# A change to a kernel

A Trainium2 kernel in raw Bass. Each change is traced through the code before it is run; then its result is given, and at the end why.

## The inputs

From the reference program:

~~~python
D_MODEL = 1024
BATCH = 1
SEQ = 1024
DEPTH = 1
CHUNK = 64
D_MIX = D_MODEL
HEAD_DIM = 64
D_A = D_MIX // 2
D_B = D_MIX - D_A
N_HEADS_A = D_A // HEAD_DIM
N_HEADS_B = D_B // HEAD_DIM
N_IDX_HEADS = 16
IDX_DIM = 64
TOPK_MAX = 256
ROPE_THETA = 500000.0
ROT_DIM = HEAD_DIM // 4
IDX_ROT_DIM = IDX_DIM // 4
RET_THETA = 10000.0
Q_BLOCK = 128
N_GROUPS = 4
EXPERTS_PER_GROUP = 8
N_EXPERTS = N_GROUPS * EXPERTS_PER_GROUP
TOP_K_FINE = 2
D_EXPERT = D_MODEL // 2
MOE_BLOCK = 128
EPS = 1e-6
SPLITS = (D_A, D_A, D_A, N_IDX_HEADS * IDX_DIM, IDX_DIM, N_IDX_HEADS, D_B, D_B, D_B, D_B)
D_IN = sum(SPLITS)
kernel_name = 'hybrid_dsa_retention_hmoe_block'
_drawn_inputs = setup_inputs
def setup_inputs(seed: int = 0) -> dict:
    key = jax.random.key(seed)
    ks = jax.random.split(key, 16)
    nrm = jax.random.normal
    D = D_MODEL
    x = nrm(ks[0], (BATCH, SEQ, D), jnp.float32)
    c = nrm(ks[1], (BATCH, D), jnp.float32)
    offs = jax.random.randint(ks[2], (BATCH, 1), 0, 4096)
    positions = (offs + jnp.arange(SEQ)[None, :]).astype(jnp.int32)
    w_ada = nrm(ks[3], (DEPTH, D, 6 * D), jnp.float32) * (0.5 * D ** -0.5)
    b_ada = 0.01 * nrm(ks[4], (DEPTH, 6 * D), jnp.float32)
    g_norm_mix = 1.0 + 0.01 * nrm(ks[5], (DEPTH, D), jnp.float32)
    w_in = nrm(ks[6], (DEPTH, D, D_IN), jnp.float32) * D ** -0.5
    w_o = nrm(ks[7], (DEPTH, D_MIX, D), jnp.float32) * D_MIX ** -0.5
    g_norm_ffn = 1.0 + 0.01 * nrm(ks[8], (DEPTH, D), jnp.float32)
    w_router_group = nrm(ks[9], (DEPTH, D, N_GROUPS), jnp.float32) * D ** -0.5
    w_router_expert = nrm(ks[10], (DEPTH, N_GROUPS, D, EXPERTS_PER_GROUP), jnp.float32) * D ** -0.5
    w_up = nrm(ks[11], (DEPTH, N_EXPERTS, D, D_EXPERT), jnp.float32) * D ** -0.5
    w_gate = nrm(ks[12], (DEPTH, N_EXPERTS, D, D_EXPERT), jnp.float32) * D ** -0.5
    w_down = nrm(ks[13], (DEPTH, N_EXPERTS, D_EXPERT, D), jnp.float32) * D_EXPERT ** -0.5
    g_norm_final = 1.0 + 0.01 * nrm(ks[14], (D,), jnp.float32)
    return {'x': x, 'c': c, 'positions': positions, 'w_ada': w_ada, 'b_ada': b_ada,
            'g_norm_mix': g_norm_mix, 'w_in': w_in, 'w_o': w_o, 'g_norm_ffn': g_norm_ffn,
            'w_router_group': w_router_group, 'w_router_expert': w_router_expert,
            'w_up': w_up, 'w_gate': w_gate, 'w_down': w_down, 'g_norm_final': g_norm_final}
def setup_inputs(seed=0):
    import zlib
    import numpy as np
    out = dict(_drawn_inputs(seed))
    spreads = {}
    factors = {'g_norm_mix': 3.696, 'g_norm_ffn': 3.459, 'g_norm_final': 5.791}
    for name, (base, spread) in spreads.items():
        noise = np.random.default_rng([zlib.crc32(name.encode()), seed]).standard_normal(out[name].shape)
        drawn = base * np.exp(spread * noise) if base else spread * noise
        out[name] = jnp.asarray(drawn.astype(out[name].dtype))
    for name, factor in factors.items():
        out[name] = (out[name] * factor).astype(out[name].dtype)
    return out
~~~

## The kernel

This version passes the check below. Parts that the changes do not touch are left out, as marked.

~~~python
from contextlib import ExitStack
import numpy as np
import concourse.bass as bass
from concourse import mybir
F32 = mybir.dt.float32
F32R = mybir.dt.float32r
I32 = mybir.dt.int32
ALU = mybir.AluOpType
ACT = mybir.ActivationFunctionType
X_AXIS = mybir.AxisListType.X
P = 128
D = 1024
S = 1024
T = S // P
KD = D // P
HD = 64
# ... lines 17 to 21 left out
NE = NG * EPG
FE = 512
KF = FE // P
EPS = 1e-6
D_IN = 4688
MAX_ITEMS = 2 * S // P + NE
HALF = KD * FE // 2
TBL = MAX_ITEMS + 2
# ... lines 30 to 32 left out
B_SPEND = (6.0, 5.0, 6.0)
MIX_SPEND = 5.0
HEADS_SPEND = (2.4, 3.2, 0, 0, 0, 0, 0, 0)
# ... lines 36 to 41 stand in the diff
PI_LO = float(np.float32(TWO_PI - PI_HI - PI_MID))
PI_IN = 3.1415925
CHUNKS_A = (("qi0", 1536, 512), ("qi1", 2048, 512), ("kiwi", 2560, 80), ("qa", 0, 512),
# ... lines 45 to 51 left out
def constant_table():
    p = np.arange(P)
    parts = {}
    parts["ident"] = np.eye(P)
    parts["before"] = (p[:, None] < p[None, :])
    parts["causal"] = (p[None, :] >= p[:, None])
    inv_a = np.float32(500000.0) ** (-np.arange(8, dtype=np.float32) / np.float32(8))
    inv_b = np.float32(10000.0) ** (-np.arange(32, dtype=np.float32) / np.float32(32))
    parts["invf"] = np.tile(np.concatenate([inv_a, inv_b])[None], (P, 1))
    lg = np.log1p(-np.exp2(-5.0 - np.arange(HB)))
    parts["kfac"] = np.exp(-(p[:, None] + 1.0) * lg[None]) * HD ** -0.5
    parts["xi"] = np.exp((p[:, None] + 1.0) * lg[None])
    parts["carry"] = np.tile(np.repeat(np.exp(P * lg), HD)[None], (P, 1))
    parts["unseen"] = np.tile(np.where(p < HD, 1.0, 0.0)[:, None], (1, HD))
# ... lines 66 to 72 stand in the diff
        off += a.shape[1]
    return np.ascontiguousarray(np.concatenate([np.asarray(a, np.float32) for a in parts.values()], 1)), at
CONST, CONST_AT = constant_table()
class Own:
    def __init__(self, engine, step):
        self.engine, self.step, self.count = engine, step, {}
        self.last = None
    def go(self, instruction, sem=None):
        sem = sem or self.step
        instruction.then_inc(sem, 1)
        self.count[sem.name] = self.count.get(sem.name, 0) + 1
        self.last = (sem, self.count[sem.name])
    def wait(self):
        self.engine.wait_ge(*self.last)
    def __call__(self, instruction, sem=None):
        self.go(instruction, sem)
        self.wait()
def block_kernel(nc, x, ccol, pos, w_ada, b_cols, b_gt1, b_sc2, b_sh2, b_gt2, g_cols, g_ffn, g_final, w_in, w_o, w_router,
                 w_up, w_gate, w_down, const, out):
    ctx = ExitStack()
    with ctx:
        def sb(name, shape, dt=F32):
            return ctx.enter_context(nc.sbuf_tensor(name, shape, dt))
        def sem(name):
            return ctx.enter_context(nc.semaphore(name))
        def sems(name, n):
            return [sem(f"{name}{i}") for i in range(n)]
        q_dram = nc.dram_tensor("q_dram", (P, 4, S), F32).ap()
# ... lines 101 to 107 stand in the diff
        BIG = sb_before("BIG", [P, 24576])
        hT = BIG[:, 0:8192].rearrange("p (k s) -> p k s", k=KD)
        ring = [BIG[:, 8192 + 4096 * i:8192 + 4096 * (i + 1)].rearrange("p (k c) -> p k c", k=KD) for i in range(2)]
        qiT = BIG[:, 16384:24576].rearrange("p (j s) -> p j s", j=8)
        ada_slot = [BIG[:, 8192:16384].rearrange("p (k c) -> p k c", k=KD),
                    BIG[:, 16384:24576].rearrange("p (k c) -> p k c", k=KD)]
        ada_late = [BIG[:, a:a + 4096].rearrange("p (k c) -> p k c", k=KD) for a in (0, 4096, 20480)]
        wb = [ring[0], ring[1],
              BIG[:, 16384:20480].rearrange("p (k c) -> p k c", k=KD),
              BIG[:, 20480:24576].rearrange("p (k c) -> p k c", k=KD)]
        wo = BIG[:, 8192:16384].rearrange("p (k c) -> p k c", k=KD)
# ... lines 119 to 125 left out
        raw = sb("raw", [P, 6, HALF])
        whi = sb("whi", [P, 4, HALF], F32R)
        wlo = sb("wlo", [P, 4, HALF], F32R)
        gt2 = sb("gt2", [P, D])[:, :]
        hhi = sb("hhi", [P, KF, P], F32R)
        hlo = sb("hlo", [P, KF, P], F32R)
        sb("spare", [P, 4096])
        xhi = sb("xhi", [P, 2, KD, P], F32R)
        xlo = sb("xlo", [P, 2, KD, P], F32R)
        sb("spare2", [P, ACC_ALL - 4096])
        cst = sb("cst", [P, CONST.shape[1]])
        ones = sb("ones", [P, P])
        WK = sb("WK", [P, 10000])
        late_sum = [BIG[:, a:a + 512] for a in (17408, 17920)] + [WK[:, 512 * m:512 * m + 512] for m in range(4)]
        def c(name):
            a, b = CONST_AT[name]
            return cst[:, a:b]
        ident = c("ident")
        cc = sb("cc", [P, KD])
        bc = sb("bc", [P, 2, KD])
        gc = sb("gc", [P, KD])
        mod = sb("mod", [P, 2, KD])
        posi = sb("posi", [P, T], I32)
# ... lines 149 to 155 stand in the diff
        cosT, sinT, nsinT = tab[:, 0], tab[:, 1], tab[:, 2]
        def work(spec):
            out_, off = {}, 0
            for name, shape in spec:
                n = int(np.prod(shape))
                v = WK[:, off:off + n]
                if len(shape) == 2:
                    v = v.rearrange("p (a b) -> p a b", a=shape[0])
                elif len(shape) == 3:
                    v = v.rearrange("p (a b c) -> p a b c", a=shape[0], b=shape[1])
                out_[name] = v
                off += n
            assert off <= 10000, off
            return out_
        W0 = work([("sq", (D,)), ("mac", (2, D)), ("dg", (512,)), ("ang", (T, 40)), ("k", (T, 40)), ("r", (T, 40)), ("c", (T, 40))])
        WA = work([("tmp", (3, 512)), ("s1", (128,)), ("s2", (128,)), ("trq", (2, 512)), ("R", (3, 1024))])
        WB = work([("qA", (2, 512)), ("kA", (2, 512)), ("qB", (512,)), ("kB", (512,)), ("v", (2, 512)),
                   ("g", (2, 512)), ("qBD", (4, 2, P)), ("kT", (4, P)), ("st", (4, P)),
                   ("y", (2, 512)), ("sq", (512,))])
        WB["S"] = KV[:, 8192:9216].rearrange("p (h n) -> p h n", h=HB)
        Wk = KV[:, 9216:10240]
        m8 = sb("m8", [P, 8])[:, :]
        WC = work([("sums", (4, 512)), ("S", (3, 1024)), ("PT", (2, 512)),
                   ("y", (512,)), ("yb", (512,)), ("yT", (8, P)), ("bias01", (256,)), ("wr", (8 * 36,)),
                   ("sq", (D,))])
# ... lines 181 to 186 left out
        WC["h2T"] = WC["yT"]
        WR = work([("e1", (T, NE)), ("e2", (T, NE)), ("A", (T, NE)), ("pre", (T, NE)), ("V", (T, NE)),
                   ("tmp", (T, NE)), ("f", (T, 8)), ("f2", (T, 8)), ("o1", (T, 8)), ("o2", (T, 8)),
# ... lines 190 to 209 stand in the diff
        f_ms = [small[:, 55 + s:56 + s] for s in range(2)]
        f_rs = [small[:, 57 + s:58 + s] for s in range(2)]
        PS = ctx.enter_context(nc.psum_tensor("PS", [P, 8, 512], F32))
# ... lines 213 to 219 left out
        G = Signals()
# ... lines 221 to 232 left out
        LATE = (("gt1", 2), ("sc2", 4), ("sh2", 3), ("gt2", 5))
        LATE_SLOT = (0, 1, 2, 0, 2, 0, 2, 0)
# ... lines 235 to 237 left out
        def tile(t):
            return slice(P * t, P * (t + 1))
# ... lines 240 to 268 left out
        TAIL = 2
        GATE, DOWN, UP = (0, 1), (2, 3), (4, 5)
        def place(i, s, q):
            if s == TAIL:
                return 6 * i + (q - 4), q
            if isinstance(i, int) and i == 0:
                return (q, q) if q in GATE else (q - 2, q - 2)
            return 6 * i + (q - 2), (2 + 6 * s + q) % 4
        def known(i, below):
            return isinstance(i, int) and i < below
        PEELED = 3
        MOST_ROUNDS = (MAX_ITEMS - PEELED - 1) // 2
# ... lines 281 to 287 left out
        def count(rounds):
            return 2 * rounds + PEELED + 1
        block = ctx.enter_context(nc.Block())
        @block.sync
        def _(sp):
# ... lines 293 to 295 left out
            for t in range(T):
                sp.dma_start(xall[:, t, :], x_v[t]).then_inc(G(f"ld_x{t}"), 16)
            for s, part in enumerate((1, 0)):
                for h in range(2):
                    sp.dma_start(ada_slot[s][:, 4 * h:4 * h + 4], wada_v[:, part, 4 * h:4 * h + 4])\
                        .then_inc(G(f"slot{2 * s + h}"), 16)
# ... lines 302 to 336 left out
            for i in range(T):
# ... lines 338 to 340 left out
                if i >= 1:
                    sp.wait_ge(G("c_ytr"), i)
                sp.dma_start(WC["yb"], yb_dram[tile(i), :]).then_inc(G("ld_yb"), 16)
                if i >= 1:
                    sp.wait_ge(G("c_x1"), i)
                    sp.dma_start(x1_dram[tile(i - 1), :], WC["x"]).then_inc(G("st_x1"), 16)
# ... lines 347 to 350 left out
                    sp.dma_start(xn_dram[tile(i - 1), :], WC["sq"]).then_inc(G("st_xn"), 16)
                    sp.wait_ge(G("st_x1"), 16 * i)
# ... lines 353 to 358 left out
            sp.dma_start(gt2, b_gt2).then_inc(G("ld_gt2"), 16)
            sp.wait_ge(G("c_x1"), T)
            sp.dma_start(x1_dram[tile(T - 1), :], WC["x"]).then_inc(G("st_x1"), 16)
            sp.wait_ge(G("c_xn"), T)
            sp.dma_start(xn_dram[tile(T - 1), :], WC["sq"]).then_inc(G("st_xn"), 16)
            sp.wait_ge(G("st_x1"), 16 * T)
            sp.wait_ge(G("r_items"), 1)
            sp.wait_ge(G("b7_ready"), len(uses7))
            rounds = nc.sync.value_load(items[0:1, 63:64], min_val=1, max_val=MOST_ROUNDS)
            def half(item, i, s, q):
                expert = nc.sync.value_load(items[0:1, item:item + 1] if isinstance(item, int) else
                                            items[0:1, bass.ds(item, 1)], min_val=0, max_val=NE - 1)
                src = (wg_v, wd_v, wu_v)[q // 2][bass.ds(expert, 1)].squeeze(0)
                h = q % 2
                if q in DOWN:
# ... lines 374 to 376 left out
                if not known(i, 1) and not (known(i, 2) and q in DOWN):
                    sp.wait_ge(G("m_lo"), place(i - 1, 0, q)[0] + 1)
                sp.dma_start(dst, src).then_inc(G(f"ld_e{q}"), 16)
            def step(i, s, last):
                for q in GATE:
                    half(i, i, s, q)
                if not known(i, 1):
                    for q in DOWN:
                        half(i - 1, i, s, q)
                for q in UP:
                    half(i, i, s, q)
# ... lines 388 to 416 stand in the diff
            own(tt(small[:, 8:16], small[:, 0:8], expo[:, :], ALU.pow), G("pool_rstd"))
            for t in range(T):
# ... lines 419 to 425 left out
            def b_root(t):
                pool.wait_ge(G("b_ms"), t + 1)
                own(tt(small[:, 40:48], small[:, 32:40], expo[:, :], ALU.pow), G("b_rs"))
            for t in range(T):
# ... lines 430 to 435 left out
                own(tt(k3, k3, c("kfac").unsqueeze(2).to_broadcast([P, HB, HD]), ALU.mult), G("b_kr"))
                if t >= 1:
                    b_root(t - 1)
            def load_late(m):
                n, h = divmod(m, 2)
                slot = LATE_SLOT[m]
                if slot in LATE_SLOT[:m]:
                    pool.wait_ge(G("late_sum"), max(k for k in range(m) if LATE_SLOT[k] == slot) + 1)
                pool.dma_start(ada_late[slot], wada_v[:, LATE[n][1], :, 512 * h:512 * h + 512])\
                    .then_inc(G(f"ld_late{slot}"), 16)
# ... lines 446 to 453 left out
            for kind, n in order:
                for m in {("late", 0): (3, 4), ("mix", 0): (5,), ("late", 1): (6,), ("late", 2): (7,)}.get((kind, n), ()):
                    load_late(m)
# ... lines 457 to 475 stand in the diff
                    if not known(i, 1):
                        pool.wait_ge(G("m_xtr"), i)
# ... lines 478 to 503 stand in the diff
            own = Own(act, G("act_step"))
            A = nc.scalar.activation
            for t in range(T):
                act.wait_ge(G(f"ld_x{t}"), 16)
                own(A(W0["sq"], xall[:, t, :], ACT.Square, accum_out=small[:, 16 + t:17 + t]), G("act_sq"))
# ... lines 509 to 511 left out
            own.go(A(flat(sinT), flat(W0["r"]), ACT.Sin))
            own.go(A(flat(nsinT), flat(W0["r"]), ACT.Sin, scale=-1.0))
            own(A(flat(cosT), flat(W0["c"]), ACT.Sin), G("rope_tab"))
            for t in range(T):
                act.wait_ge(G("xt_ready"), t + 1)
# ... lines 517 to 529 stand in the diff
                act.wait_ge(G("a_proj"), u + 1)
                if name == "va":
# ... lines 532 to 536 left out
                        act.wait_ge(G("a_tr"), m - 2)
                    dst = WA["tmp"][:, m % 3, 0:w]
# ... lines 539 to 546 stand in the diff
                act.wait_ge(G("sc_ready"), u + 1)
                if u >= 3:
                    act.wait_ge(G("sc_acc"), u - 2)
                own.go(A(WA["R"][:, u % 3, 0:K], PS[:, b:b + 2, :].rearrange("p b c -> p (b c)")[:, 0:K], ACT.Relu),
# ... lines 551 to 553 left out
            def b_evacuate(t):
# ... lines 555 to 558 left out
                own.go(A(WB["qBD"][0:64, :, 0, :], pq[0:64], ACT.Copy))
                own.go(A(WB["qBD"][64:128, :, 1, :], pq[64:128], ACT.Copy), G("b_qbd"))
                act.wait_ge(G("b_trk"), t + 1)
                own.go(A(WB["kT"], PS[:, 5, :].rearrange("p (j n) -> p j n", j=4), ACT.Copy), G("b_kT"))
            act.wait_ge(G("sc_acc"), NU)
            for t in range(T):
# ... lines 565 to 568 left out
                own.go(A(WB["v"][:, t % 2], PS[:, 2, :], ACT.Copy), G("b_v"))
                act.wait_ge(G("b_proj"), 4 * t + 4)
                own.go(A(WB["g"][:, t % 2], PS[:, 3, :], ACT.Silu), G("b_g"))
# ... lines 572 to 575 left out
            for kind, i in order:
                if kind == "heads":
                    i, lo, hi = i
                    K = cols_of(i)
                    for h in range(lo, hi + 1):
                        u = HA * i + h
                        if h < hi:
                            act.wait_ge(G("c_soft"), u + 1)
                            S_ = WC["S"][:, u % 3, 0:K]
                            own.go(A(S_, S_, ACT.Exp, bias=nmax[:, u % 4:u % 4 + 1], scale=-1.0,
                                     accum_out=ssum[:, i % 2, h:h + 1]), G("c_exp"))
                        if h > lo:
                            for g in range(groups(i)):
# ... lines 589 to 593 left out
                                own.go(A(WC["PT"][:, n % 2, 0:w], PS[:, 4 + n % 2, 0:w], ACT.Copy), G("c_pt"))
                if kind == "mix":
                    act.wait_ge(G("c_ytr"), i + 1)
                    own.go(A(WC["yT"], PS[:, 4:6, :].rearrange("p b (k n) -> p (b k) n", k=4), ACT.Copy), G("c_yT"))
                if kind == "norm":
# ... lines 599 to 602 left out
                    own.go(A(WC["sq"], WC["x"], ACT.Square, accum_out=small[:, 52:53]), G("c_sq"))
                if kind == "route":
                    act.wait_ge(G("c_htr"), i + 1)
                    own.go(A(WC["h2T"], PS[:, 4:6, :].rearrange("p b (k n) -> p (b k) n", k=4), ACT.Copy), G("c_h2"))
            act.wait_ge(G("r_arg"), 1)
            own.go(A(flat(WR["cg"]), flat(WR["cg"]), ACT.Exp))
            own(A(WR["e2x"], WR["e2x"], ACT.Exp), G("r_exp"))
            act.wait_ge(G("r_done"), 1)
            rounds = nc.scalar.value_load(items[0:1, 63:64], min_val=1, max_val=MOST_ROUNDS)
            def high(i, s, q):
                n, slot = place(i, s, q)
                act.wait_ge(G(f"ld_e{q}"), 16 * i + 16 if q not in DOWN else 16 * i)
                if not (isinstance(n, int) and n < 4):
                    act.wait_ge(G("m_used"), n - 3)
                nc.scalar.activation(whi[:, slot], raw[:, q], ACT.Copy).then_inc(G("m_hi"), 1)
            def high_rows(i, s):
# ... lines 619 to 633 stand in the diff
                    .then_inc(G("m_hhi"), 1)
            def step(i, s, last):
                if not known(i, 1):
                    high_hidden(i - 1)
                high(i, s, UP[0])
                act.wait_ge(G("m_used"), place(i, s, GATE[1])[0] + 1)
                if not known(i, 1):
                    act.wait_ge(G("m_h"), i)
                nc.scalar.activation(WM["hs"], PS[:, 2, :], ACT.Silu).then_inc(G("m_silu"), 1)
                high(i, s, UP[1])
# ... lines 644 to 655 stand in the diff
            for q in GATE:
# ... lines 657 to 678 stand in the diff
            V = nc.vector
            def own_columns(bank, scratch, at, h, signal):
                s3 = scratch.rearrange("p (k n) -> p k n", k=4)
                own(V.tensor_tensor(s3, PS[:, bank, :].rearrange("p (k n) -> p k n", k=4),
                                    ident.unsqueeze(1).to_broadcast([P, 4, P]), ALU.mult), signal)
# ... lines 684 to 688 left out
            own(V.tensor_tensor(W0["ang"], posf[:, :].unsqueeze(2).to_broadcast([P, T, 40]),
                                c("invf").unsqueeze(1).to_broadcast([P, T, 40]), ALU.mult))
# ... lines 691 to 700 left out
            own(V.tensor_scalar(small[:, 0:8], small[:, 16:24], 1.0 / D, EPS, ALU.mult, ALU.add), G("dve_ms"))
            dve.wait_ge(G("pool_rstd"), 1)
            for t in range(T):
                own.go(V.tensor_scalar(xall[:, t, :], xall[:, t, :], small[:, 8 + t:9 + t], None, ALU.mult),
                       G("xn_ready"))
            for n in range(2 * KD):
                s, k = divmod(n, KD)
                mac = W0["mac"][:, s]
                if n % 4 == 0:
                    dve.wait_ge(G(f"slot{n // 4}"), 16)
# ... lines 711 to 779 left out
            own.wait()
# ... lines 781 to 806 left out
            def late_sums(parts):
                for m in parts:
                    slot = LATE_SLOT[m]
                    w_, total = ada_late[slot], late_sum[m % 6]
                    dve.wait_ge(G(f"ld_late{slot}"), 16 * LATE_SLOT[:m + 1].count(slot))
# ... lines 812 to 843 left out
            own.wait()
# ... lines 845 to 868 left out
                    own.go(V.tensor_tensor(WB["S"][:, 4 * half:4 * half + 4],
                                           PS[:, 6 + half, :].rearrange("p (h n) -> p h n", h=4),
                                           c("causal").unsqueeze(1).to_broadcast([P, 4, P]), ALU.mult),
                           G("b_sm") if half else None)
# ... lines 873 to 913 left out
            def negated_logits(u):
# ... lines 915 to 922 left out
                own.go(V.tensor_tensor_reduce(
                    out=WC["S"][:, u % 3, 0:K], in0=PS[:, b:b + 2, :].rearrange("p b c -> p (b c)")[:, 0:K],
                    in1=bias, scale=-HD ** -0.5, scalar=3.0e38, op0=ALU.add, op1=ALU.min,
                    accum_out=nmax[:, u % 4:u % 4 + 1]), G("c_soft"))
            negated_logits(0)
            negated_logits(1)
            for kind, i in order:
# ... lines 930 to 939 left out
                if kind == "late":
                    row = LATE[i][0]
# ... lines 942 to 953 left out
                if kind == "rows":
# ... lines 955 to 957 left out
                    if i >= 1:
                        dve.wait_ge(G("c_ytr"), i)
# ... lines 960 to 972 left out
                        own(V.tensor_tensor(WC["sq"][:, part], PS[:, 7, :], WC["gt1"][:, part], ALU.mult),
                            G("b7_free"))
# ... lines 975 to 981 left out
                    own(V.scalar_tensor_tensor(WC["sq"], WC["x"], small[:, 49:50], WC["sc2"], ALU.mult, ALU.mult))
                    own(V.tensor_tensor(WC["sq"], WC["sq"], WC["sh2"], ALU.add), G("c_xn"))
# ... lines 984 to 986 left out
            dve.wait_ge(G("st_x1"), 16 * T)
# ... lines 988 to 1014 left out
            for e, o in (("e1", "o1"), ("e2", "o2")):
                own(V.tensor_tensor(WR[e].rearrange("p t (g e) -> p t g e", g=NG),
                                    WR["G"].unsqueeze(3).to_broadcast([P, T, NG, EPG]),
                                    WR[o].unsqueeze(2).to_broadcast([P, T, NG, EPG]), ALU.mult))
            own(V.tensor_tensor(WR["A"], WR["e1"], WR["e2"], ALU.add))
            own(V.memset(WR["pre"][:, 0], 0.0))
            for t in range(1, T):
                own(V.tensor_tensor(WR["pre"][:, t], WR["pre"][:, t - 1], WR["A"][:, t - 1], ALU.add))
            own(V.tensor_tensor(WR["cnt"], WR["pre"][:, T - 1], WR["A"][:, T - 1], ALU.add), G("r_dve"))
# ... lines 1024 to 1028 left out
            for k in range(1, T):
                own(V.scalar_tensor_tensor(nb, WR["cnt"], float(P * k), nb, ALU.is_gt, ALU.add))
            own(V.tensor_copy(ends[:, 0], nb))
            for n, step in enumerate((1, 2, 4, 8, 16)):
# ... lines 1033 to 1036 left out
            it2 = WR["it"][0:1, 0:MAX_ITEMS * NE].rearrange("p (i e) -> p i e", i=MAX_ITEMS)
            own(V.tensor_tensor(it2, end[0:1].unsqueeze(1).to_broadcast([1, MAX_ITEMS, NE]),
                                c("iota")[0:1, 0:MAX_ITEMS].unsqueeze(2).to_broadcast([1, MAX_ITEMS, NE]),
                                ALU.is_le))
            own(V.tensor_reduce(WR["ef"][0:1, 0:MAX_ITEMS], it2, X_AXIS, ALU.add))
            own(V.tensor_scalar(WR["ef"][0:1, 0:MAX_ITEMS], WR["ef"][0:1, 0:MAX_ITEMS], float(NE - 1), None,
                                ALU.min))
            own(V.tensor_scalar(WR["h"][0:1, 0:MAX_ITEMS // 2], c("even")[0:1, :], end[0:1, NE - 1:NE], None,
                                ALU.is_lt))
            own(V.tensor_reduce(WR["h"][0:1, 32:33], WR["h"][0:1, 0:MAX_ITEMS // 2], X_AXIS, ALU.add))
            own(V.tensor_scalar(WR["h"][0:1, 32:33], WR["h"][0:1, 32:33], (PEELED + 1) / 2, None, ALU.subtract))
            own(V.tensor_copy(items[0:1, 0:MAX_ITEMS], WR["ef"][0:1, 0:MAX_ITEMS]))
            own(V.tensor_copy(items[0:1, 63:64], WR["h"][0:1, 32:33]), G("r_items"))
            own(V.tensor_tensor(WR["start"], end, nb, ALU.subtract))
            own(V.scalar_tensor_tensor(WR["V"], WR["start"].unsqueeze(1).to_broadcast([P, T, NE]), float(P), rank,
                                       ALU.mult, ALU.add))
# ... lines 1053 to 1059 stand in the diff
            it3 = WR["it"][:, 0:768].rearrange("p (r k) -> p r k", r=16)
            own(V.tensor_scalar(WR["h48"], c("iota")[:, 1:49], float(P), None, ALU.mult))
            own(V.tensor_tensor(it3, row16.unsqueeze(2).to_broadcast([P, 16, 48]),
# ... lines 1063 to 1078 stand in the diff
                dve.wait_ge(G("m_hi"), n + 1)
                V.tensor_tensor(wlo[:, slot], raw[:, q], whi[:, slot].bitcast(F32), ALU.subtract)\
                    .then_inc(G("m_lo"), 1)
            def low_rows(i, s):
                dve.wait_ge(G("m_xhi"), i + 1)
                V.tensor_tensor(xlo[:, s], PS[:, 0:2, :].rearrange("p b (k n) -> p (b k) n", k=4),
                                xhi[:, s].bitcast(F32), ALU.subtract).then_inc(G("m_xlo"), 1)
            def low_hidden(i):
# ... lines 1087 to 1096 stand in the diff
                low(i, s, UP[0])
                low(i, s, UP[1])
                if not last:
# ... lines 1100 to 1111 stand in the diff
            for q in GATE:
# ... lines 1113 to 1138 stand in the diff
            mm, tr = nc.tensor.matmul, nc.tensor.transpose
            def turn_rows(rows, bank):
                for k in range(KD):
                    last = tr(PS[:, bank + k // 4, P * (k % 4):P * (k % 4) + P], rows[:, P * k:P * k + P], ident)
# ... lines 1143 to 1150 left out
            for s in range(2):
                pe.wait_ge(G("mac_done"), s + 1)
                for h in range(2):
                    last = mm(PS[:, 2 * s + h, :], ones[:, :], W0["mac"][:, s, 512 * h:512 * h + 512], start=True,
# ... lines 1155 to 1281 left out
            for kind, i in order:
# ... lines 1283 to 1304 left out
                if kind == "late":
                    for h in range(2):
                        pe.wait_ge(G("late_sum"), 2 * i + h + 1)
                        bank7(("late", i, h))
                        mm(PS[:, 7, :], ones[:, :], late_sum[(2 * i + h) % 6], start=True, stop=True)\
                            .then_inc(G("b7_ready"), 1)
                if kind == "mix":
# ... lines 1312 to 1317 left out
                    last.then_inc(G("c_ytr"), 1)
                    pe.wait_ge(G("c_yT"), i + 1)
                    pe.wait_ge(G("ld_wo"), 16)
                    for h in range(2):
                        bank7(("mix", i, h))
                        for k in range(KD):
                            last = mm(PS[:, 7, :], WC["yT"][:, k, :], wo[:, k, 512 * h:512 * h + 512], start=(k == 0),
                                      stop=(k == KD - 1))
                        last.then_inc(G("b7_ready"), 1)
                if kind == "route":
                    pe.wait_ge(G("c_xn"), i + 1)
                    turn_rows(WC["sq"], 4).then_inc(G("c_htr"), 1)
# ... lines 1330 to 1332 left out
                    for k in range(KD):
                        last = mm(PS[:, 7, 0:36], WC["h2T"][:, k, :], WC["wr"][:, 36 * k:36 * k + 36],
                                  start=(k == 0), stop=(k == KD - 1))
                    last.then_inc(G("b7_ready"), 1)
            pe.wait_ge(G("r_dve"), 1)
            rank = PS[:, 0, 0:256]
            mm(rank, c("before"), WR["A"].rearrange("p t e -> p (t e)"), start=True, stop=False)
# ... lines 1340 to 1348 stand in the diff
                pe.wait_ge(G(f"ld_rows{s}"), 8 * (i - s) + 16)
                if not known(i, 1):
                    pe.wait_ge(G("m_xlo"), i)
                spread = WM["Xg"][:, s].rearrange("p (n k) -> p k n", k=KD)
                for k in range(KD):
                    last = tr(PS[:, k // 4, P * (k % 4):P * (k % 4) + P], spread[:, k], ident)
                last.then_inc(G("m_xtr"), 1)
            def split_product(out_, x_hi, x_lo, w_hi, w_lo, first, final):
                mm(out_, x_hi, w_hi, start=first, stop=False)
                mm(out_, x_hi, w_lo, start=False, stop=False)
                return mm(out_, x_lo, w_hi, start=False, stop=final)
            def rows_half(i, s, q, bank):
                n, slot = place(i, s, q)
                pe.wait_ge(G("m_lo"), n + 1)
                h = q % 2
                for k in range(4):
                    part = slice(512 * k, 512 * k + 512)
                    last = split_product(PS[:, bank, :], xhi[:, s, 4 * h + k], xlo[:, s, 4 * h + k],
                                         whi[:, slot, part], wlo[:, slot, part], h == 0 and k == 0, h == 1 and k == 3)
                last.then_inc(G("m_used"), 1)
            def turn_hidden(i):
                pe.wait_ge(G("m_h"), i + 1)
                spread = WM["h"].rearrange("p (n k) -> p k n", k=KF)
                for k in range(KF):
                    last = tr(PS[:, 4, P * k:P * k + P], spread[:, k], ident)
                last.then_inc(G("m_htr"), 1)
# ... lines 1375 to 1381 stand in the diff
                    pe.wait_ge(G("m_lo"), n + 1)
                    for h in range(2):
                        for k in range(2):
                            part = slice(1024 * k + 512 * h, 1024 * k + 512 * h + 512)
                            kk = 2 * (q % 2) + k
                            last = split_product(PS[:, 5 + h, :], hhi[:, kk], hlo[:, kk], whi[:, slot, part],
                                                 wlo[:, slot, part], kk == 0, kk == KF - 1)
                    last.then_inc(G("m_used"), 1)
            def step(i, s, last):
                pe.wait_ge(G("m_xlo"), i + 1)
                if not known(i, 1):
                    pe.wait_ge(G("m_silu"), i)
                rows_half(i, s, GATE[0], 2)
                if not known(i, 1):
# ... lines 1396 to 1399 left out
                if not known(i, 1):
                    down(i, s)
                    pe.wait_ge(G("m_h"), i)
# ... lines 1403 to 1405 left out
            steps(pe, rounds, step)
            turn_hidden(count(rounds) - 1)
            down(count(rounds), TAIL)
_OUT = "out_dram"
def kernel(**inputs):
    import concourse.bacc as _bacc
    from concourse.bass_utils import run_bass_kernel_spmd as _run
    a = {k: np.asarray(v) for k, v in inputs.items()}
    def cols(v):
        return v.reshape(KD, P).T
    b = a["b_ada"][0].reshape(6, D)
# ... lines 1417 to 1448 left out
~~~

## The check

Each version is built for the chip and then run in the instruction-level simulator with its race detector on. The run must end, and the outputs must be finite and agree with the reference within bounds. A version can fail by a data race, a semaphore race, a deadlock, NaN or inf, wrong values, a read of memory that it has not written, or a refusal by the build. The simulator fills memory that was never written with NaN and refuses most reads of bytes that still belong to an earlier tile.

## Change 1, to the kernel above

~~~diff
--- before.py
+++ after.py
@@ -36,6 +36,7 @@
 TAKEN = -3.4e38
 NEG_LOGIT = -1.0e30
 ROUND = 12582912.0
+NO_TOKEN = 4096
 TWO_PI = 2.0 * np.pi
 PI_HI = 6.28125
 PI_MID = float(np.float32(np.round((TWO_PI - PI_HI) * 2**20) / 2**20))
@@ -66,7 +67,7 @@
     parts["desc"] = np.tile(np.arange(8, 0, -1)[None], (P, 1))
     parts["iota"] = np.tile(np.arange(P)[None], (P, 1))
     parts["even"] = np.tile(2 * np.arange(MAX_ITEMS // 2)[None], (P, 1))
-    parts["token"] = p[:, None] + P * np.arange(T)[None]
+    parts["token"] = p[:, None] + P * np.arange(T)[None] - NO_TOKEN
     at, off = {}, 0
     for name, a in parts.items():
         at[name] = (off, off + a.shape[1])
@@ -101,7 +102,6 @@
         yb_dram = nc.dram_tensor("yb_dram", (S, DMIX), F32).ap()
         x1_dram = nc.dram_tensor("x1_dram", (S, D), F32).ap()
         xn_dram = nc.dram_tensor("xn_dram", (S, D), F32).ap()
-        y_dram = nc.dram_tensor("y_dram", (MAX_ITEMS * P, D), F32).ap()
         before = ExitStack()
         def sb_before(name, shape):
             return before.enter_context(nc.sbuf_tensor(name, shape, F32))
@@ -149,7 +149,6 @@
         posf = sb("posf", [P, T])
         tab = sb("tab", [P, 3, T, 40])
         wsc = sb("wsc", [P, T, NIH])
-        zero = sb("zero", [P, 512])
         small = sb("small", [P, 64])
         expo = sb("expo", [P, 8])
         L = sb("L", [P, T, 36])
@@ -190,20 +189,19 @@
                    ("ca", (T, 8)), ("G", (T, NG)), ("cg", (T, NG)), ("m", (T,)), ("gm", (T,)), ("t1", (T,)),
                    ("t2", (T,)), ("e2x", (T,)), ("cnt", (NE,)), ("nb", (NE,)), ("ends", (2, NE)), ("start", (NE,)),
                    ("row", (2, T)), ("q", (2, T)), ("r", (2, T)), ("h48", (48,)), ("it", (MAX_ITEMS * NE,)),
-                   ("ohp", (2, P)), ("ohi", (2, 64)), ("ef", (64,)), ("h", (64,))])
-        WM = work([("Xg", (2, D)), ("xT", (KD, P)), ("h", (FE,)), ("hs", (FE,)), ("Y", (2, D))])
-        NF = 4
+                   ("ef", (64,)), ("h", (64,))])
+        WR["ohp"] = WK[:, 6312:6312 + 16 * P].rearrange("p (r n) -> p r n", r=16)
+        WR["ohi"] = WK[:, 8360:8360 + 16 * 2 * TBL].rearrange("p (r a n) -> p r a n", r=16, a=2)
+        WM = work([("h", (FE,)), ("hs", (FE,)), ("gap", (1192,)), ("Y", (2, D)), ("Xg", (2, D))])
         raw_all = raw[:, :, :].rearrange("p q c -> p (q c)")
-        WF = {name: [raw_all[:, D * (NF * n + s):D * (NF * n + s + 1)] for s in range(NF)]
-              for n, name in enumerate(("y1", "y2"))}
-        WF["sq"] = raw_all[:, 8 * D:9 * D]
-        WF["x"] = [WK[:, 6144 + D * s:6144 + D * (s + 1)] for s in range(2)] + \
-            [raw_all[:, D * s:D * (s + 1)] for s in (9, 10)]
-        WF["gf"] = WK[:, 8192:8192 + D]
+        WF = {"x": [raw_all[:, D * t:D * t + D] for t in range(T)], "sq": raw_all[:, 8 * D:9 * D],
+              "gf": WK[:, 8360:8360 + D]}
         sw = sb("sw", [P, 2, T])
-        srow = sb("srow", [P, 2, T], I32)
         tbl = sb("tbl", [P, TBL], I32)
-        gidx = sb("gidx", [P, 2 * NF], I32)
+        gidx = sb("gidx", [P, 2], I32)
+        sidx = sb("sidx", [P, 2], I32)
+        tw = sb("tw", [P, TBL])
+        wcol = sb("wcol", [P, 2])
         ssum = sb("ssum", [P, 2, 8])
         nmax = sb("nmax", [P, 4])
         items = sb("items", [1, 64], I32)
@@ -388,29 +386,22 @@
                 if known(i, 1):
                     sp.wait_ge(G("r_done"), 1)
                     sp.dma_start(WF["gf"], g_final).then_inc(G("ld_gf"), 16)
-                    for t in range(2):
-                        sp.dma_start(WF["x"][t], x1_dram[tile(t), :]).then_inc(G(f"ld_x{t}"), 16)
             steps(sp, rounds, step)
             for q in DOWN:
                 half(count(rounds) - 1, count(rounds), TAIL, q)
             sp.wait_ge(G("m_end"), 1)
-            for t in range(2, NF):
+            for t in range(T):
                 sp.dma_start(WF["x"][t], x1_dram[tile(t), :]).then_inc(G(f"ld_x{t}"), 16)
             for t in range(T):
                 sp.wait_ge(G("f_out"), t + 1)
-                sp.dma_start(out[tile(t), :], WF["x"][t % NF]).then_inc(G(f"slot{t % NF}"), 16)
-                n = t - 1 + NF
-                if NF <= n < T:
-                    sp.wait_ge(G(f"slot{n % NF}"), 16 + 16 * (n // NF))
-                    sp.dma_start(WF["x"][n % NF], x1_dram[tile(n), :]).then_inc(G(f"ld_x{n}"), 16)
-            for s in range(NF):
-                sp.wait_ge(G(f"slot{s}"), 16 + 16 * (T // NF))
+                sp.dma_start(out[tile(t), :], WF["x"][t]).then_inc(G(f"slot{t % 4}"), 16)
+            for s in range(4):
+                sp.wait_ge(G(f"slot{s}"), 16 + 16 * (T // 4))
         @block.gpsimd
         def _(pool):
             own = Own(pool, G("pool_step"))
             tt = nc.gpsimd.tensor_tensor
             own.go(nc.gpsimd.memset(expo[:, :], -0.5))
-            own(nc.gpsimd.memset(zero[:, :], 0.0), G("pool_zeros"))
             own(nc.gpsimd.memset(ones[:, :], 1.0), G("pool_ones"))
             own(nc.gpsimd.memset(KV[:, 8192:10240], 0.0), G("pool_zero"))
             pool.wait_ge(G("dve_ms"), 1)
@@ -457,19 +448,35 @@
                 if kind == "norm":
                     pool.wait_ge(G("c_ms"), n + 1)
                     own(tt(small[:, 49:50], small[:, 48:49], expo[:, 0:1], ALU.pow), G("c_rs"))
+            pool.wait_ge(G("c_ytr"), T)
+            own(nc.gpsimd.memset(WM["Xg"], 0.0), G("xg_clear"))
             pool.wait_ge(G("r_done"), 1)
             pool.wait_ge(G("st_xn"), 16 * T)
+            pool.wait_ge(G("st_x1"), 16 * T)
             rounds = nc.gpsimd.value_load(items[0:1, 63:64], min_val=1, max_val=MOST_ROUNDS)
             def take_index(column, s):
                 nc.gpsimd.tensor_copy(gidx[:, s:s + 1], column).then_inc(G("m_idx"), 1)
             def gather(s):
                 nc.gpsimd.indirect_dma_start(
                     out=WM["Xg"][:, s], out_offset=None, in_=xn_dram,
-                    in_offset=bass.IndirectOffsetOnAxis(ap=gidx[:, s:s + 1], axis=0)).then_inc(G(f"ld_rows{s}"), 16)
+                    in_offset=bass.IndirectOffsetOnAxis(ap=gidx[:, s:s + 1], axis=0),
+                    bounds_check=S - 1, oob_is_err=False).then_inc(G(f"ld_rows{s}"), 16)
+            def add_rows(s):
+                nc.gpsimd.indirect_dma_start(
+                    out=x1_dram, out_offset=bass.IndirectOffsetOnAxis(ap=sidx[:, s:s + 1], axis=0),
+                    in_=WM["Y"][:, s], in_offset=None, bounds_check=S - 1, oob_is_err=False,
+                    compute_op=ALU.add).then_inc(G(f"st_y{s}"), 16)
+            def column(table, i):
+                return table[:, i:i + 1] if known(i, PEELED + 1) else table[:, bass.ds(i, 1)]
+            def take_place(i, s):
+                nc.gpsimd.tensor_copy(sidx[:, s:s + 1], column(tbl, i)).then_inc(G("m_place"), 1)
+            def take_weight(i, s):
+                nc.gpsimd.tensor_copy(wcol[:, s:s + 1], column(tw, i)).then_inc(G("m_w"), 1)
             for i in range(2):
                 take_index(tbl[:, i:i + 1], i)
             pool.wait_ge(G("m_idx"), 2)
             gather(0)
+            take_weight(0, 0)
             def step(i, s, last):
                 if not last:
                     pool.wait_ge(G("m_idx"), i + 2)
@@ -478,26 +485,27 @@
                     pool.wait_ge(G(f"ld_rows{s}"), 8 * (i - s) + 16)
                     take_index(tbl[:, i + 2:i + 3] if known(i, PEELED) else tbl[:, bass.ds(i + 2, 1)], s)
                     gather(1 - s)
+                if not known(i, 1):
+                    pool.wait_ge(G("m_place"), i)
+                    if not known(i, 2):
+                        pool.wait_ge(G(f"st_y{s}"), 8 * (i - s))
+                    pool.wait_ge(G("m_yd"), i)
+                take_place(i, s)
+                if not last:
+                    take_weight(i + 1, 1 - s)
+                if not known(i, 1):
+                    add_rows(1 - s)
             steps(pool, rounds, step)
+            pool.wait_ge(G("st_y0"), 8 * count(rounds))
+            pool.wait_ge(G("m_yd"), count(rounds))
+            pool.wait_ge(G("m_place"), count(rounds))
+            take_weight(count(rounds) - 1, 1)
+            add_rows(1)
             pool.wait_ge(G("m_end"), 1)
             def f_root(t):
                 pool.wait_ge(G("f_ms"), t + 1)
                 own(tt(f_rs[t % 2], f_ms[t % 2], expo[:, 0:1], ALU.pow), G("f_rs"))
-            def gather_pair(t):
-                s = t % NF
-                if t >= NF:
-                    pool.wait_ge(G("f_sum"), t - NF + 1)
-                for e, name in enumerate(("y1", "y2")):
-                    column = gidx[:, 2 * s + e:2 * s + e + 1]
-                    own(nc.gpsimd.tensor_copy(column, srow[:, e, t:t + 1]))
-                    nc.gpsimd.indirect_dma_start(
-                        out=WF[name][s], out_offset=None, in_=y_dram,
-                        in_offset=bass.IndirectOffsetOnAxis(ap=column, axis=0)).then_inc(G(f"f_y{s}"), 16)
-            for t in range(NF - 1):
-                gather_pair(t)
-            for t in range(T):
-                if t + NF - 1 < T:
-                    gather_pair(t + NF - 1)
+            for t in range(T):
                 f_root(t)
         @block.scalar
         def _(act):
@@ -517,13 +525,6 @@
                 b = 4 + 2 * (t % 2)
                 own.go(A(hT[:, :, tile(t)], PS[:, b:b + 2, :].rearrange("p b (k n) -> p (b k) n", k=4), ACT.Copy),
                        G("hT_raw"))
-            act.wait_ge(G("pool_zeros"), 1)
-            def zero_rows(n):
-                n, h = divmod(n, 2)
-                rows = slice(n * MAX_ITEMS // 4 * P, (n + 1) * MAX_ITEMS // 4 * P)
-                act.dma_start(y_dram[rows, 512 * h:512 * h + 512].rearrange("(i p) c -> p i c", p=P),
-                              zero[:, :].unsqueeze(1).to_broadcast([P, MAX_ITEMS // 4, 512]))\
-                    .then_inc(G(f"st_y{h}"), 16)
             def a_copy(u):
                 name, _, w = CHUNKS_A[u // T]
                 t = u % T
@@ -539,8 +540,6 @@
                 own.go(A(dst, PS[:, u % 4, 0:w], ACT.Copy), G("a_copied"))
             for u in range(NA1 * T):
                 a_copy(u)
-                if T <= u < T + 8:
-                    zero_rows(u - T)
             for u in range(NU):
                 K = cols_of(FIRST_SCORED + u // NIH)
                 b = 2 * (u % 3)
@@ -619,15 +618,6 @@
                 act.wait_ge(G("m_xtr"), i + 1)
                 nc.scalar.activation(xhi[:, s], PS[:, 0:2, :].rearrange("p b (k n) -> p (b k) n", k=4), ACT.Copy)\
                     .then_inc(G("m_xhi"), 1)
-            def down_half(i, s, after):
-                act.wait_ge(G("m_used"), after + 1)
-                act.wait_ge(G(f"st_y{s}"), 8 * (i - s) + 64)
-                nc.scalar.activation(WM["Y"][:, s, 0:512], PS[:, 5, :], ACT.Copy).then_inc(G("m_ya"), 1)
-            def store(i, s):
-                act.wait_ge(G("m_ya"), i + 1)
-                act.wait_ge(G("m_yd"), i + 1)
-                rows = slice(i * P, (i + 1) * P) if known(i, PEELED) else bass.ds(i * P, P)
-                act.dma_start(y_dram[rows, :], WM["Y"][:, s]).then_inc(G(f"st_y{s}"), 16)
             def high_hidden(i):
                 act.wait_ge(G("m_htr"), i + 1)
                 nc.scalar.activation(hhi[:, :, :], PS[:, 4, :].rearrange("p (k n) -> p k n", k=KF), ACT.Copy)\
@@ -644,12 +634,8 @@
                 if not last:
                     high_rows(i + 1, 1 - s)
                     high(i + 1, 1 - s, GATE[0])
-                if not known(i, 1):
-                    down_half(i - 1, 1 - s, place(i, s, DOWN[1])[0])
                 if not last:
                     high(i + 1, 1 - s, GATE[1])
-                if not known(i, 1):
-                    store(i - 1, 1 - s)
                 for q in DOWN:
                     high(i + 1, TAIL if last else 1 - s, q)
             high_rows(0, 0)
@@ -657,22 +643,13 @@
                 high(0, 0, q)
             steps(act, rounds, step)
             high_hidden(count(rounds) - 1)
-            down_half(count(rounds) - 1, 1, place(count(rounds), TAIL, DOWN[1])[0])
-            store(count(rounds) - 1, 1)
-            act.wait_ge(G("m_idx"), count(rounds) + 1)
-            act.wait_ge(G("st_y0"), 8 * count(rounds) + 64)
-            act.wait_ge(G("st_y1"), 8 * count(rounds) + 64)
+            act.wait_ge(G("m_hlo"), count(rounds))
+            act.wait_ge(G("st_y0"), 8 * count(rounds))
+            act.wait_ge(G("st_y1"), 8 * count(rounds))
             own(A(small[:, 62:63], expo[:, 0:1], ACT.Copy), G("m_end"))
-            def f_scale(t):
-                act.wait_ge(G(f"f_y{t % NF}"), 32 * (t // NF + 1))
-                y1 = WF["y1"][t % NF]
-                own(A(y1, y1, ACT.Copy, scale=sw[:, 0, t:t + 1]), G("f_scaled"))
-            f_scale(0)
-            for t in range(T):
-                if t < T - 1:
-                    f_scale(t + 1)
-                act.wait_ge(G("f_sum"), t + 1)
-                own(A(WF["sq"], WF["x"][t % NF], ACT.Square, accum_out=small[:, 53 + t % 2:54 + t % 2]), G("f_sq"))
+            for t in range(T):
+                act.wait_ge(G(f"ld_x{t}"), 32)
+                own(A(WF["sq"], WF["x"][t], ACT.Square, accum_out=small[:, 53 + t % 2:54 + t % 2]), G("f_sq"))
         @block.vector
         def _(dve):
             own = Own(dve, G("dve_step"))
@@ -1053,7 +1030,6 @@
             for e, name in enumerate(("e1", "e2")):
                 own(V.tensor_tensor(WR["tmp"], WR[name], WR["V"], ALU.mult))
                 own(V.tensor_reduce(WR["row"][:, e], WR["tmp"], X_AXIS, ALU.add))
-                own(V.tensor_copy(srow[:, e, :], WR["row"][:, e]))
             row16 = WR["row"].rearrange("p e t -> p (e t)")
             q16 = WR["q"].rearrange("p e t -> p (e t)")
             r16 = WR["r"].rearrange("p e t -> p (e t)")
@@ -1063,16 +1039,25 @@
                                 WR["h48"].unsqueeze(1).to_broadcast([P, 16, 48]), ALU.is_ge))
             own(V.tensor_reduce(q16, it3, X_AXIS, ALU.add))
             own(V.scalar_tensor_tensor(r16, q16, -float(P), row16, ALU.mult, ALU.add))
-            for n in range(2 * T):
-                e, t = divmod(n, T)
-                if n >= 2:
-                    dve.wait_ge(G("r_acc"), n - 1)
-                own.go(V.tensor_scalar(WR["ohp"][:, n % 2], c("iota"), WR["r"][:, e, t:t + 1], None, ALU.is_equal))
-                own.go(V.tensor_scalar(WR["ohi"][:, n % 2], c("iota")[:, 0:64], WR["q"][:, e, t:t + 1],
-                                       c("token")[:, t:t + 1], ALU.is_equal, ALU.mult), G("r_oh"))
+            ohp, ohi = WR["ohp"], WR["ohi"]
+            own.go(V.tensor_tensor(ohi[:, :, 1], c("iota")[:, 0:TBL].unsqueeze(1).to_broadcast([P, 16, TBL]),
+                                   q16.unsqueeze(2).to_broadcast([P, 16, TBL]), ALU.is_equal))
             own.wait()
-            dve.wait_ge(G("r_acc"), 2 * T)
-            own(V.tensor_copy(tbl[:, :], PS[:, 2, 0:TBL]), G("r_done"))
+            for e in range(2):
+                own.go(V.tensor_tensor(ohi[:, 8 * e:8 * e + 8, 0], ohi[:, 8 * e:8 * e + 8, 1],
+                                       c("token").unsqueeze(2).to_broadcast([P, T, TBL]), ALU.mult))
+            own.go(V.tensor_tensor(ohp[:, 0:8], c("iota").unsqueeze(1).to_broadcast([P, 8, P]),
+                                   r16[:, 0:8].unsqueeze(2).to_broadcast([P, 8, P]), ALU.is_equal))
+            own.wait()
+            for e in range(2):
+                own.go(V.tensor_tensor(ohi[:, 8 * e:8 * e + 8, 1], ohi[:, 8 * e:8 * e + 8, 1],
+                                       sw[:, e, :].unsqueeze(2).to_broadcast([P, T, TBL]), ALU.mult),
+                       G("r_oh") if e == 0 else None)
+            own.go(V.tensor_tensor(ohp[:, 8:16], c("iota").unsqueeze(1).to_broadcast([P, 8, P]),
+                                   r16[:, 8:16].unsqueeze(2).to_broadcast([P, 8, P]), ALU.is_equal), G("r_oh"))
+            dve.wait_ge(G("r_acc"), 1)
+            own(V.tensor_copy(tw[:, :], PS[:, 2, TBL:2 * TBL]))
+            own(V.tensor_scalar(tbl[:, :], PS[:, 2, 0:TBL], float(NO_TOKEN), None, ALU.add), G("r_done"))
             rounds = nc.vector.value_load(items[0:1, 63:64], min_val=1, max_val=MOST_ROUNDS)
             def low(i, s, q):
                 n, slot = place(i, s, q)
@@ -1087,10 +1072,12 @@
                 dve.wait_ge(G("m_hhi"), i + 1)
                 V.tensor_tensor(hlo[:, :, :], PS[:, 4, :].rearrange("p (k n) -> p k n", k=KF),
                                 hhi[:, :, :].bitcast(F32), ALU.subtract).then_inc(G("m_hlo"), 1)
-            def down_half(i, s, after):
+            def down_rows(i, s, after):
                 dve.wait_ge(G("m_used"), after + 1)
-                dve.wait_ge(G(f"st_y{s}"), 8 * (i - s) + 64)
-                V.tensor_copy(WM["Y"][:, s, 512:1024], PS[:, 6, :]).then_inc(G("m_yd"), 1)
+                if not known(i, 2):
+                    dve.wait_ge(G(f"st_y{s}"), 8 * (i - s))
+                V.tensor_tensor(WM["Y"][:, s], PS[:, 5:7, :].rearrange("p b c -> p (b c)"), gt2, ALU.mult)\
+                    .then_inc(G("m_yd"), 1)
             def step(i, s, last):
                 if not known(i, 1):
                     low_hidden(i - 1)
@@ -1100,12 +1087,14 @@
                     low(i + 1, 1 - s, GATE[0])
                     low_rows(i + 1, 1 - s)
                 if not known(i, 1):
-                    down_half(i - 1, 1 - s, place(i, s, DOWN[1])[0])
+                    down_rows(i - 1, 1 - s, place(i, s, DOWN[1])[0])
                 if not last:
                     low(i + 1, 1 - s, GATE[1])
                 dve.wait_ge(G("m_silu"), i + 1)
                 dve.wait_ge(G("m_used"), place(i, s, UP[1])[0] + 1)
-                V.tensor_tensor(WM["h"], WM["hs"], PS[:, 3, :], ALU.mult).then_inc(G("m_h"), 1)
+                dve.wait_ge(G("m_w"), i + 1)
+                V.scalar_tensor_tensor(WM["h"], WM["hs"], wcol[:, s:s + 1], PS[:, 3, :], ALU.mult, ALU.mult)\
+                    .then_inc(G("m_h"), 1)
                 for q in DOWN:
                     low(i + 1, TAIL if last else 1 - s, q)
             low_rows(0, 0)
@@ -1113,26 +1102,19 @@
                 low(0, 0, q)
             steps(dve, rounds, step)
             low_hidden(count(rounds) - 1)
-            down_half(count(rounds) - 1, 1, place(count(rounds), TAIL, DOWN[1])[0])
+            down_rows(count(rounds) - 1, 1, place(count(rounds), TAIL, DOWN[1])[0])
             dve.wait_ge(G("m_end"), 1)
             dve.wait_ge(G("ld_gf"), 16)
             def f_finish(t):
-                xf = WF["x"][t % NF]
+                xf = WF["x"][t]
                 dve.wait_ge(G("f_rs"), t + 1)
                 own(V.scalar_tensor_tensor(xf, xf, f_rs[t % 2], WF["gf"], ALU.mult, ALU.mult), G("f_out"))
             for t in range(T):
                 s = t % 2
-                xf, y1, y2 = WF["x"][t % NF], WF["y1"][t % NF], WF["y2"][t % NF]
-                dve.wait_ge(G(f"f_y{t % NF}"), 32 * (t // NF + 1))
-                dve.wait_ge(G("f_scaled"), t + 1)
-                own(V.scalar_tensor_tensor(y1, y2, sw[:, 1, t:t + 1], y1, ALU.mult, ALU.add))
-                own(V.tensor_tensor(y1, y1, gt2, ALU.mult))
-                dve.wait_ge(G(f"ld_x{t}"), 32)
-                own(V.tensor_tensor(xf, xf, y1, ALU.add), G("f_sum"))
+                dve.wait_ge(G("f_sq"), t + 1)
+                own(V.tensor_scalar(f_ms[s], small[:, 53 + s:54 + s], 1.0 / D, EPS, ALU.mult, ALU.add), G("f_ms"))
                 if t >= 1:
                     f_finish(t - 1)
-                dve.wait_ge(G("f_sq"), t + 1)
-                own(V.tensor_scalar(f_ms[s], small[:, 53 + s:54 + s], 1.0 / D, EPS, ALU.mult, ALU.add), G("f_ms"))
             f_finish(T - 1)
         @block.tensor
         def _(pe):
@@ -1340,9 +1322,11 @@
             mm(rank, ones[:, :], WR["pre"].rearrange("p t e -> p (t e)"), start=False, stop=True)
             mm(PS[:, 1, 0:NE], ones[:, :], WR["cnt"], start=True, stop=True).then_inc(G("r_pe"), 1)
             for n in range(2 * T):
-                pe.wait_ge(G("r_oh"), n + 1)
-                mm(PS[:, 2, 0:64], WR["ohp"][:, n % 2], WR["ohi"][:, n % 2], start=(n == 0),
-                   stop=(n == 2 * T - 1)).then_inc(G("r_acc"), 1)
+                if n % T == 0:
+                    pe.wait_ge(G("r_oh"), n // T + 1)
+                last = mm(PS[:, 2, 0:2 * TBL], WR["ohp"][:, n], WR["ohi"][:, n].rearrange("p a n -> p (a n)"),
+                          start=(n == 0), stop=(n == 2 * T - 1))
+            last.then_inc(G("r_acc"), 1)
             pe.wait_ge(G("r_done"), 1)
             rounds = nc.tensor.value_load(items[0:1, 63:64], min_val=1, max_val=MOST_ROUNDS)
             def turn(i, s):
@@ -1375,7 +1359,6 @@
             def down(i, s):
                 pe.wait_ge(G("m_hlo"), i)
                 if not known(i, 2):
-                    pe.wait_ge(G("m_ya"), i - 1)
                     pe.wait_ge(G("m_yd"), i - 1)
                 for q in DOWN:
                     n, slot = place(i, s, q)
~~~

### Trace

1. The diff, hunk by hunk.
- `NO_TOKEN = 4096`; `token` constants become token − 4096.
- `y_dram` and `zero` go; `ohp`/`ohi` move to WK 6312 and 8360; WM is re-laid; WF x, sq sit in `raw`, gf in WK 8360; `sidx`, `tw`, `wcol` are new.
- SP: the final x1 loads all come after `m_end`.
- Pool: `Xg` memset, bounded gathers, `add_rows` accumulating into `x1_dram`, `take_place`, `take_weight`; `gather_pair` goes.
- ACT: zeroing, `down_half`, `store`, `f_scale` go; the final Square loop loses its wait on `f_sum`.
- DVE: batched one-hots, `tw`/`tbl` copies, `down_rows` over PSUM banks 5 and 6, h scaled by `wcol`, shorter final loop.
- PE: 16 table matmuls into bank 2 of width 2·TBL; `m_ya` wait removed.

2. Sizes. MAX_ITEMS = 16 + 32 = 48, TBL = 50, so the matmul output is 100 columns, inside bank 2. WM: 512 + 512 + 1192 = 2216, Y to 4264, Xg to 6312. WR in the new spec ends at 3880. `ohp` covers 6312 to 8360, `ohi` 8360 to 9960, under 10000. `raw` is 6·2048 = 12288 columns; x takes 8192 and sq 1024. Everything fits.

3. Table values. An occupied place sums to token − 4096 and an empty one to 0; adding 4096 gives the token or 4096. With `bounds_check=S - 1` and `oob_is_err=False`, 4096 is skipped by both gather and add. Xg rows skipped on the first trips would be unwritten, but `own(nc.gpsimd.memset(WM["Xg"], 0.0), G("xg_clear"))` writes them and waits. The memset covers WC S from 4264, PT, and y up to 6312; `c_ytr` at T comes from PE's transpose of the last y, after its reads of S and PT. Rows left from earlier items are finite and are not added anywhere. Closed.

4. One-hots. `ohi[:, :, 1]` is written, then `own.wait()`, then half 0 is derived, then `own.wait()`, and only then is half 1 scaled by `sw` in place. PE waits `r_oh` 1 at n = 0 and 2 at n = 8; DVE waits `r_acc` 1 before reading bank 2. DVE is a strict FIFO, as the Trainium skill's PSUM page states, so the second `r_oh` follows the scaling of half e = 1. Closed.

5. Does `ohi` overwrite live data? WC's sq lies at 8736 to 9760, inside `ohi`. The store of sq for tile 7 increments `st_xn`; the printed DVE lines wait on `st_x1` at 16·T but none on `st_xn`. Lines 988 to 1014 are left out, and a wait could be among them. This stays open and no verdict rests on it.

6. Accumulating adds. A token belongs to two experts, so adds of successive items may hit one row; the DMA page of the Trainium skill says accumulates on the same bytes must be separated by a semaphore wait. At step i = 1, item 0 is added with no earlier add. At i = 2 (s = 0) Pool waits `st_y0` ≥ 16, item 0 done, then adds item 1. At i = 5 (s = 1) it waits `st_y1` ≥ 32, items 1 and 3 done, then adds item 4. The tail waits `st_y0` at 8·count before the last odd item. Every add follows its predecessor; initial `x1_dram` contents are covered by `st_x1` at 16·T.

7. Y, sidx, wcol. `down_rows` for item 2 waits `st_y0` ≥ 16, so Y slot 0 has been read. `take_place` at i = 2 follows the same wait, and `m_place` ≥ i covers the index before the add. `take_weight(i + 1, 1 - s)` overwrites the weight of item i − 1 after `m_yd` ≥ i, which follows `m_h` ≥ i through turn_hidden, `m_hlo` and the down matmuls. The repeated `take_weight(count(rounds) - 1, 1)` is redundant and follows `m_yd` at count, when the last h was long read. Could it deadlock? DVE's step i needs `m_w` i + 1, produced in Pool step i − 1, which needs only `m_yd` i − 1. No cycle.

8. PE's `down` at step i waits `m_yd` ≥ i − 1, covering evacuation of banks 5 and 6, now both read by DVE alone, so dropping `m_ya` is sound. `down_rows` has one PSUM input, and so has the h product; both are legal on VectorE.

9. Entry to the final stage. ACT's `m_end` follows `st_y0` and `st_y1` at 8·count, so all adds have landed, and `raw` has been consumed by high and low. SP then loads the eight x tiles into distinct parts of `raw`; `ld_x{t}` reaches 32. gf overlaps `ohi`, but it follows `r_done`, hence PE's reads.

10. The final Square loop:
`act.wait_ge(G(f"ld_x{t}"), 32)` then `own(A(WF["sq"], WF["x"][t], ACT.Square, accum_out=small[:, 53 + t % 2:54 + t % 2]), G("f_sq"))`.
The accumulator has two columns. t = 0 writes 53, t = 1 writes 54, t = 2 writes 53 again, t = 7 writes 54. DVE reads column 53 for t = 0 in `own(V.tensor_scalar(f_ms[s], small[:, 53 + s:54 + s], ...), G("f_ms"))` after `f_sq` ≥ 1. What makes ACT's t = 2 wait for that read? Its only waits are `ld_x2`, satisfied by an SP load issued unconditionally after `m_end`, and its own `f_sq`. ACT never waits on `f_ms`, `f_rs` or `f_out`.

11. The removed code had that order: ACT waited `f_sum` ≥ t + 1, and DVE gave `f_sum` of tile 2 after computing `f_ms` of tile 0. The deletion of the y1/y2 sum took the wait along. SP does not supply it either: loads are not throttled by `f_out`, since all eight go out before the output loop. So ACT's write of column 53 at t = 2 and DVE's read of it at t = 0 are unordered, and the same pair recurs to t = 7. DVE also spends time in `f_finish` waiting on Pool's root, so ACT can run well ahead, and a late read would take a later tile's sum.

12. The neighbouring pairs hold. f_ms column t is rewritten after `f_finish(t - 2)`, which waited `f_rs` t − 1, so Pool had read it. f_rs is rewritten after `f_ms` t + 1, which follows DVE's f_finish(t − 2). x in place is scaled after `f_sq`.

13. Weighing: build, capacity, values and deadlock show no printed fault. The accumulator column reuse of steps 10 and 11 is unordered on every schedule, a write against a read in SBUF that the detector should report; the sq overlap of step 5 would be the same class. A data race is the forecast.

Verdict before the run: it fails with a data race (chance of passing: 5 in 100).

### Result

The version failed with a data race.

~~~text
RaceCondition: Single-core race (core 0)
WRITE(small) without proper synchronization with prior op READ(small) which is DVE instruction #1631, but this WRITE is only synchronized with DVE instructions through #1630.
Prior Instruction I-5510 : DVE TensorScalarPtr wait:S[f_sq]>=1 out=[dt.float32@small_set+55:[[64, 128], [1, 1]]] in=[dt.float32@small_set+53:[[64, 128], [1, 1]], 0.0009765625, 0.000001] op0=AluOpType.mult reverse0=False op1=AluOpType.add reverse1=False apply_transpose=False is_tensor_scalar_addr=False is_scalar_tensor_tensor=False is_tensor_tensor_scan=False negate_second_output=False  update:S[f_ms]++1
Current Instruction I-2543 : ACT Activation wait:S[ld_x2]>=32 out=[dt.float32@raw_set+8192:[[12288, 128], [1, 1024]], dt.float32@small_set+53:[[64, 128], [1, 1]]] in=[dt.float32@raw_set+2048:[[12288, 128], [1, 1024]], 0, 1, 0] func=ActivationFunctionType.Square  update:S[f_sq]++1
~~~

## Trying a fix

Step 10 found this fault: DVE I-5510 (#1631) reads `small` column 53 for tile 0, and ACT I-2543, the Square of tile 2, rewrites it after `ld_x2` alone. ACT needs `f_ms` at t - 1 before reusing tile t - 2's column.

~~~diff
--- before.py
+++ after.py
@@ -650,4 +650,6 @@
             for t in range(T):
                 act.wait_ge(G(f"ld_x{t}"), 32)
+                if t >= 2:
+                    act.wait_ge(G("f_ms"), t - 1)
                 own(A(WF["sq"], WF["x"][t], ACT.Square, accum_out=small[:, 53 + t % 2:54 + t % 2]), G("f_sq"))
         @block.vector
~~~

`f_ms` reaches t - 1 when DVE has finished reading tile t - 2's sum, so the column is free. DVE needs only `f_sq` t - 1 and Pool's earlier roots for that, so no cycle forms. Later `f_ms` increments follow the counted ones. Only the rest of the final loop and the comparison of values, unseen so far, leave doubt; the neighbouring columns are ordered by `f_rs`. Chance of passing: 90 in 100.

The patched version passed the check.

The pass confirms that the message's fault is gone and that the values agree; the patched version was not run on a chip. The added wait cures the race and gives up ACT's freedom to run more than two tiles ahead of DVE. The forecast's "needs only" is too strong: DVE's final loop also stands behind `dve.wait_ge(G("m_end"), 1)` and `dve.wait_ge(G("ld_gf"), 16)`. The `f_rs` columns are ordered by `f_ms`, not by `f_rs`.

## Why change 1 failed

The deciding rule is in the Trainium skill's overview: engines run in parallel and synchronize only through semaphores. Before the change ACT's `f_sum` wait carried the order from DVE's read back to ACT. A chip is exposed too: DVE also waits on Pool's `f_rs`, so a delayed read could take a later tile's sum. Whether it does so in practice was not run.

The trace in hindsight. Steps 10 and 11 decided it, and they hold.

Step 7 is false where it says Pool step i − 1 "needs only `m_yd` i − 1". The printed step also waits on `m_idx`, `ld_rows{s}`, `m_place`, from its later trips on `st_y{s}`, and on `m_xtr`. The patched version, with those waits unchanged, ended, so no deadlock followed.

Step 5 rested on left-out lines: the sq and `ohi` overlap (8736 to 9760 inside 8360 to 9960). The patched version has the same overlap and the detector raised nothing there; that settles it for the simulator only. Step 3's claim that `c_ytr` follows PE's reads of S and PT also leans on lines not printed. Its word "unwritten" is too strong: printed ACT lines had already filled part of those columns of `WK`, as WB's `g` (4096 to 5120) and `kT` (6144 to 6656), so without the memset a skipped row would hold old values there.

To carry over. When a change deletes a stage between two engines, list the semaphore waits deleted with it. Then check that every buffer those waits protected, such as an alternating scratch column, still has a wait or a chain of waits from its reader back to the engine that rewrites it.
